# A change to a kernel

A Trainium2 kernel in Tile. Each change is traced through the code before it is run; then its result is given, and at the end why.

## The inputs

From the reference program:

~~~python
D_MODEL = 1024
BATCH = 1
SEQ = 1024
DEPTH = 1
DA_HEADS = 4
DA_QK_DIM = 64
DA_V_DIM = 2 * DA_QK_DIM
DA_QK_WIDTH = DA_HEADS * 2 * DA_QK_DIM
DA_WIDTH = DA_HEADS * DA_V_DIM
DN_HEADS = 4
DN_K_DIM = 128
DN_V_DIM = 128
DN_WIDTH = DN_HEADS * DN_V_DIM
DN_QKV_WIDTH = DN_HEADS * (2 * DN_K_DIM + DN_V_DIM)
CONV_WIDTH = 4
CHUNK = 64
MIX_WIDTH = DA_WIDTH + DN_WIDTH
D_FF = 4 * D_MODEL
Q_BLOCK = 128
EPS = 1e-6
IN_WIDTH = 2 * DA_QK_WIDTH + DA_WIDTH + DN_QKV_WIDTH + DN_WIDTH + 2 * DN_HEADS
SPLIT_1 = DA_QK_WIDTH
SPLIT_2 = SPLIT_1 + DA_QK_WIDTH
SPLIT_3 = SPLIT_2 + DA_WIDTH
SPLIT_4 = SPLIT_3 + DN_QKV_WIDTH
SPLIT_5 = SPLIT_4 + DN_WIDTH
SPLIT_6 = SPLIT_5 + DN_HEADS
kernel_name = "hymba_diffattn_gdn_sqrelu"
_drawn_inputs = setup_inputs
def setup_inputs(seed: int = 0) -> dict:
    key = jax.random.key(seed)
    ks = jax.random.split(key, 20)
    f32 = jnp.float32
    nrm = lambda k, shape, s: jax.random.normal(k, shape, f32) * s
    dt = jnp.exp(jax.random.uniform(ks[12], (DEPTH, DN_HEADS), f32, math.log(1e-3), math.log(1e-1)))
    return {
        "x": jax.random.normal(ks[0], (BATCH, SEQ, D_MODEL), f32),
        "norm1_w": 1.0 + nrm(ks[1], (DEPTH, D_MODEL), 0.02),
        "w_in": nrm(ks[2], (DEPTH, D_MODEL, IN_WIDTH), D_MODEL ** -0.5),
        "lambda_q1": nrm(ks[3], (DEPTH, DA_QK_DIM), 0.1),
        "lambda_k1": nrm(ks[4], (DEPTH, DA_QK_DIM), 0.1),
        "lambda_q2": nrm(ks[5], (DEPTH, DA_QK_DIM), 0.1),
        "lambda_k2": nrm(ks[6], (DEPTH, DA_QK_DIM), 0.1),
        "q_norm_w": 1.0 + nrm(ks[7], (DEPTH, DA_QK_DIM), 0.02),
        "k_norm_w": 1.0 + nrm(ks[8], (DEPTH, DA_QK_DIM), 0.02),
        "da_out_norm_w": 1.0 + nrm(ks[9], (DEPTH, DA_V_DIM), 0.02),
        "conv_w": nrm(ks[10], (DEPTH, CONV_WIDTH, DN_QKV_WIDTH), CONV_WIDTH ** -0.5),
        "A_log": jnp.log(jax.random.uniform(ks[11], (DEPTH, DN_HEADS), f32, 1.0, 16.0)),
        "dt_bias": dt + jnp.log(-jnp.expm1(-dt)),
        "dn_out_norm_w": 1.0 + nrm(ks[13], (DEPTH, DN_V_DIM), 0.02),
        "w_out": nrm(ks[14], (DEPTH, MIX_WIDTH, D_MODEL), MIX_WIDTH ** -0.5),
        "norm2_w": 1.0 + nrm(ks[15], (DEPTH, D_MODEL), 0.02),
        "w_up": nrm(ks[16], (DEPTH, D_MODEL, D_FF), D_MODEL ** -0.5),
        "w_down": nrm(ks[17], (DEPTH, D_FF, D_MODEL), D_FF ** -0.5),
    }
def setup_inputs(seed=0):
    import zlib
    import numpy as np
    out = dict(_drawn_inputs(seed))
    spreads = {}
    factors = {'lambda_q1': 4.156,
     'lambda_k1': 3.019,
     'lambda_q2': 8.0,
     'q_norm_w': 5.334,
     'k_norm_w': 5.876,
     'da_out_norm_w': 5.063,
     'dn_out_norm_w': 7.342,
     'norm2_w': 3.504}
    for name, (base, spread) in spreads.items():
        noise = np.random.default_rng([zlib.crc32(name.encode()), seed]).standard_normal(out[name].shape)
        drawn = base * np.exp(spread * noise) if base else spread * noise
        out[name] = __import__('jax').numpy.asarray(drawn.astype(out[name].dtype))
    for name, factor in factors.items():
        out[name] = (out[name] * factor).astype(out[name].dtype)
    return out
~~~

## The kernel

This version passes the check below. Parts that the changes do not touch are left out, as marked.

~~~python
import math
from contextlib import ExitStack
import concourse.bass as bass
import concourse.tile as tile
from concourse import mybir
from concourse.masks import make_identity
from concourse._compat import with_exitstack
F32 = mybir.dt.float32
F32R = mybir.dt.float32r
BF16 = mybir.dt.bfloat16
AF = mybir.ActivationFunctionType
ALU = mybir.AluOpType
AX = mybir.AxisListType
PSUM = bass.MemoryType.PSUM
DRAM = bass.MemoryType.DRAM
P = 128
SEQ = 1024
DM = 1024
KB = DM // P
NT = SEQ // P
HEADS = 4
DQK = 64
FF = 4096
EPS = 1e-6
LAM_INIT = 0.8 - 0.6 * math.exp(0.0)
UC = 260
MARGIN = 0.25
SCAN_START = 18000.0
MIX_T = 5000.0
MIX_A = 2500.0
DMA_T = 2500.0
AHEAD = 2
class Interleave:
    HOP = 180.0
    def __init__(self):
        self.now, self.held, self.queue, self.turns, self.streams, self.count = 0.0, {}, {}, {}, [], 0
    def add(self, prio, gen, delay=0.0, res=None):
        self.streams.append([prio, self.count, gen, self.now + delay, res])
        self.count += 1
        self.streams.sort(key=lambda x: x[:2])
    def pe(self, ns):
        self.now += ns
    def slot(self, eng, t, ns):
        busy = self.queue.setdefault(eng, [])
        busy[:] = [iv for iv in busy if iv[1] > self.now]
        for a, b in busy:
            if t + ns <= a:
                break
            t = max(t, b)
        busy.append((t, t + ns))
        busy.sort()
        return t + ns
    def chain(self, *ops, start=None):
        t = self.now if start is None else start
        prev = None
        for eng, ns in ops:
            t = self.slot(eng, t + (self.HOP if eng != prev else 0.0), ns)
            prev = eng
        return t + self.HOP + MARGIN * (t - (self.now if start is None else start))
    def hold(self, res, until):
        self.held[res] = until
    def bank(self, name, n=2, at=0.0):
        res = None
        while res != (name, self.turns.get(name, 0) % n):
            res = (name, self.turns.get(name, 0) % n)
            yield at, res
        self.turns[name] = self.turns.get(name, 0) + 1
        self.held[res] = 1e12
        return res
    def run(self):
        while self.streams:
            at = [max(x[3], self.held.get(x[4], 0.0)) for x in self.streams]
            i = next((i for i, t in enumerate(at) if t <= self.now), None)
            if i is None:
                self.now = min(at)
                continue
            x = self.streams[i]
            try:
                x[3], x[4] = next(x[2])
            except StopIteration:
                self.streams.remove(x)
def act(n, accum=False):
    return "S", 55.0 + 0.83 * n + (93.0 if accum else 0.0)
def vec(n, extra=0.0):
    return "V", 68.0 + 1.045 * n + extra
def powr(n):
    return "G", 180.0 + 285.0 * n
# ... lines 88 to 94 left out
):
    nc = tc.nc
    V, S, G, T = nc.vector, nc.scalar, nc.gpsimd, nc.tensor
# ... lines 98 to 103 left out
    const = ctx.enter_context(tc.tile_pool(name="const", bufs=1))
    dram = ctx.enter_context(tc.tile_pool(name="dram", bufs=1, space=DRAM))
    hpool = ctx.enter_context(tc.tile_pool(name="hpool", bufs=1))
    wctx = ctx.enter_context(ExitStack())
    wpool = wctx.enter_context(tc.tile_pool(name="wpool", bufs=1, side="right"))
    whpool = wctx.enter_context(tc.tile_pool(name="whpool", bufs=1, side="right"))
    FORMS = {"wraw": (wpool, [P, 2 * UC], F32, 2), "wL0": (wpool, [P, KB * UC], F32R, 1),
# ... lines 111 to 114 left out
    def laid(tag):
        if tag in ahead:
            return ahead.pop(tag)
        pool, shape, dt, bufs = FORMS[tag]
        return pool.tile(shape, dt, tag=tag, name=tag, bufs=bufs)
    def staged(tag):
        turns[tag] += 1
        return laid(f"{tag}{1 - turns[tag] % 2}")
    smalls = []
    for tag in ("wraw", "wL0", 0, 1, 2, "wL1", "padL", "wH0", "nss", "nr", "nrt", 3, "wH1", "padH"):
        if tag in FORMS:
            ahead[tag] = laid(tag)
        elif tag in range(4):
            smalls.append((wpool, whpool)[tag // 3].tile([P, 32], F32, name=f"small{tag}"))
        else:
            (wpool if tag == "padL" else whpool).tile([P, 8 if tag == "padL" else 80], F32, name=tag)
    zg_d = dram.tile([NT, P, 512], F32, name="zg_d")
    park_d = dram.tile([HEADS, NT, P, 5, P], F32, name="park_d")
    mixn_d = dram.tile([NT, P, 512], F32, name="mixn_d")
    mixa_d = dram.tile([NT, P, 512], F32, name="mixa_d")
    fsx_d = dram.tile([P, 1024], F32, name="fsx_d")
    fsg_d = dram.tile([P, 1024], F32, name="fsg_d")
    qk_d = dram.tile([2, 2, NT, P, 2, 2, P], F32, name="qk_d")
    v_d = dram.tile([2, NT, P, 2, P], F32, name="v_d")
    acc_d = dram.tile([NT, P, DM], F32, name="acc_d")
    ud = {i: dram.tile([FF // 512, P, 2, 512], F32, name=f"ud{i}") for i in range(1, 8)}
    hH = hpool.tile([P, KB, SEQ], F32R, name="hH")
    hL = hpool.tile([P, KB, SEQ], F32R, name="hL")
    def load_unit(src, ranges, k0=0, nk=KB, eng=None, rp=None):
# ... lines 144 to 149 left out
        for k in range(0, nk, st):
            raw = rp.tile([P, 2 * UC], F32, tag="wraw", name="wraw", bufs=8) if rp else laid("wraw")
# ... lines 152 to 159 left out
    def mm3(ps, lh, ll, rh, rl, n):
        for k in range(n):
            T.matmul(ps, lh(k), rh(k), start=(k == 0), stop=False)
            T.matmul(ps, lh(k), rl(k), start=False, stop=False)
            T.matmul(ps, ll(k), rh(k), start=False, stop=(k == n - 1))
    def nat(ps, tb, w, c0, c1, k0=0, nk=KB):
        wh, wl = w
        sl = slice(tb * P, (tb + 1) * P)
        mm3(ps, lambda k: hH[:, k0 + k, sl], lambda k: hL[:, k0 + k, sl],
            lambda k: wh[:, k, c0:c1], lambda k: wl[:, k, c0:c1], nk)
    def trn(ps, w, c0, hf):
        wh, wl = w
        sl = slice(hf * 512, (hf + 1) * 512)
        mm3(ps, lambda k: wh[:, k, c0:c0 + P], lambda k: wl[:, k, c0:c0 + P],
            lambda k: hH[:, k, sl], lambda k: hL[:, k, sl], KB)
    ident = const.tile([P, P], F32, name="ident")
    make_identity(nc, ident)
    neghalf = const.tile([P, 32], F32, name="neghalf")
    V.memset(neghalf, -0.5)
    poshalf = const.tile([P, 4], F32, name="poshalf")
    V.memset(poshalf, 0.5)
    def rstd(o, ss, scale, eps, pool, tag, n):
        t = pool.tile([P, n], F32, tag=tag, name=tag) if pool else laid(tag)
        V.tensor_scalar(t, ss, scale, eps, ALU.mult, ALU.add)
        G.tensor_tensor(o, t, neghalf[:, :n], ALU.pow)
    def to_hT(src, tb, psp, tag, k0=0, nk=KB, keep=None):
        sl = slice(tb * P, (tb + 1) * P)
        for g in range(0, nk, 4):
            ps = psp.tile([P, 512], F32, tag=tag, name="ps_tr")
            for j in range(4):
                T.transpose(ps[:, j * P:(j + 1) * P], src[:, (g + j) * P:(g + j + 1) * P], ident)
            psv = ps.rearrange("p (k t) -> p k t", k=4)
            ks = slice(k0 + g, k0 + g + 4)
            if keep is not None:
                S.copy(keep, psv)
            S.copy(hH[:, ks, sl], psv)
            V.tensor_tensor(hL[:, ks, sl], psv, hH[:, ks, sl].bitcast(F32), ALU.subtract)
    def normed(dst, src, wb, pool):
        sq = pool.tile([P, DM], F32, tag="nsq", name="nsq", bufs=1)
        ss = pool.tile([P, 2], F32, tag="nss", name="nss", bufs=2)
        S.activation(sq, src, AF.Square, accum_out=ss[:, 0:1])
        r = pool.tile([P, 1], F32, tag="nr", name="nr", bufs=2)
        rstd(r, ss[:, 0:1], 1.0 / DM, EPS, pool, "nrt", 1)
        V.scalar_tensor_tensor(dst, src, r, wb, ALU.mult, ALU.mult)
    pctx = ctx.enter_context(ExitStack())
    pj = pctx.enter_context(tc.tile_pool(name="pj", bufs=2, space=PSUM))
    p1ctx = ctx.enter_context(ExitStack())
    ph = p1ctx.enter_context(tc.tile_pool(name="ph", bufs=2, space=PSUM, side="right"))
    pm = p1ctx.enter_context(tc.tile_pool(name="pm", bufs=2, space=PSUM, side="right"))
    pt_ = p1ctx.enter_context(tc.tile_pool(name="pt_", bufs=2, space=PSUM, side="right"))
    spctx = ExitStack()
    sp = spctx.enter_context(tc.tile_pool(name="sp", bufs=1, reuse_waits="tile"))
    n1ctx = ExitStack()
    n1 = n1ctx.enter_context(tc.tile_pool(name="n1", bufs=1, side="right"))
    ab = const.tile([P, NT, 8], F32, name="ab")
    w1b = n1.tile([P, DM], F32, name="w1b")
    v4 = lambda t: t.rearrange("p (c d) -> p c d", d=P)
    def load_x(tb, parts=1):
        xt = n1.tile([P, DM], F32, tag="xt", name="xt", bufs=4)
        for i in range(parts):
            c = slice(i * DM // parts, (i + 1) * DM // parts)
            x_last[0] = nc.sync.dma_start(xt[:, c], x2[tb * P:(tb + 1) * P, c])
        return xt
    x_last = [None]
    def z_unit(u):
        ops = [staged(t).rearrange("p (k c) -> p k c", k=KB) for t in ("wH", "wL")]
        raws = []
        for k in range(0, KB, 2):
            raw = n1.tile([P, 2 * UC], F32, tag="wraw", name="wraw", bufs=8).rearrange("p (k c) -> p k c", k=2)
            nc.sync.dma_start(raw, w_in_v[:, k:k + 2, 3072 + UC * u:3072 + UC * (u + 1)])
            raws.append(raw)
        return ops, raws
    xt0 = load_x(0, 2)
    w1r = n1.tile([KB, P], F32, name="w1r")
# ... lines 234 to 236 left out
    nc.sync.dma_start(w1b, norm1_w.partition_broadcast(P))
    wz.append(z_unit(1))
    w1c = n1.tile([P, KB], F32, name="w1c")
    hF = n1.tile([P, KB, P], F32, name="hF")
    def z_part(tb, u, ps, ks):
        (wh, wl), raws = wz[u]
        sl = slice(tb * P, (tb + 1) * P)
        for k in ks:
            if tb == 0:
                T.matmul(ps[:, :UC], hF[:, k, :], raws[k // 2][:, k % 2, :], start=(k == 0), stop=(k == KB - 1))
                continue
            T.matmul(ps[:, :UC], hH[:, k, sl], wh[:, k, :], start=(k == 0), stop=False)
            T.matmul(ps[:, :UC], hH[:, k, sl], wl[:, k, :], start=False, stop=False)
            T.matmul(ps[:, :UC], hL[:, k, sl], wh[:, k, :], start=False, stop=(k == KB - 1))
    def z_gate(tb, u, ps):
        n = UC if u == 0 else 252
        th = n1.tile([P, UC], F32, tag="zth", name="zth", bufs=2)
        S.activation(th[:, :n], ps[:, :n], AF.Tanh, scale=0.5)
        zg = n1.tile([P, UC], F32, tag="zg", name="zg", bufs=2)
        V.scalar_tensor_tensor(zg[:, :n], th[:, :n], 1.0, ps[:, :n], ALU.add, ALU.mult)
        if u == 1:
            V.tensor_copy(ab[:, tb, :], ps[:, 252:260])
        nc.sync.dma_start(zg_d[tb, :, UC * u:UC * u + n], zg[:, :n])
    def z_round(u, i):
        S.copy(wz[u][0][0][:, 2 * i:2 * i + 2], wz[u][1][i])
    def z_rest(u, i):
        wh, wl = [x[:, 2 * i:2 * i + 2] for x in wz[u][0]]
        V.tensor_tensor(wl, wz[u][1][i], wh.bitcast(F32), ALU.subtract)
    def z_bank():
        return pj.tile([P, 512], F32, tag="pj", name="ps_z")
    hns_ = {}
    def z_norm(tb):
        if tb < NT:
            hns_[tb] = n1.tile([P, DM], F32, tag="hn", name="hn", bufs=2)
            normed(hns_[tb], xts.pop(tb) if tb in xts else load_x(tb), w1b, n1)
    with tc.manual_schedule(engines={T.engine, V.engine, S.engine}):
        ps = ph.tile([P, 512], F32, tag="ph", name="ps_w")
# ... lines 274 to 278 left out
        sq = n1.tile([P, DM], F32, tag="nsq", name="nsq", bufs=1)
        ss = n1.tile([P, 2], F32, tag="nss", name="nss", bufs=2)
# ... lines 281 to 284 left out
        r0 = n1.tile([P, 1], F32, tag="nr", name="nr", bufs=2)
# ... lines 286 to 289 left out
        hn0 = n1.tile([P, DM], F32, tag="hn", name="hn", bufs=2)
        pts = []
        for i, c in enumerate(cuts):
            V.tensor_scalar(hn0[:, c], xt0[:, c], r0, None, ALU.mult)
            pts.append(pt_.tile([P, 512], F32, tag="pt", name="ps_tr"))
# ... lines 295 to 326 left out
    ones = n1.tile([P, P], F32, name="ones")
    V.memset(ones, 1.0)
    identb = const.tile([P, P], BF16, name="identb")
    V.tensor_copy(identb, ident)
    tri = sp.tile([P, P], F32, name="tri")
    G.affine_select(tri, ones, pattern=[[1, P]], compare_op=ALU.is_ge, fill=0.0,
                    base=0, channel_multiplier=-1)
    caus_f = n1.tile([P, P], F32, name="caus_f")
# ... lines 335 to 337 left out
    caus = const.tile([P, P], BF16, name="caus")
# ... lines 339 to 341 left out
    rows = n1.tile([50, P], F32, name="rows")
# ... lines 343 to 346 left out
    pv = const.tile([P, 50], F32, name="pv")
    ps = ph.tile([P, 512], F32, tag="ph", name="ps_pv")
    T.transpose(ps[:, :50], rows, ident[:50, :50])
    V.tensor_copy(pv, ps[:, :50])
    qw = const.tile([P, 1], F32, name="qw")
    V.tensor_scalar(qw, pv[:, 48:49], DQK ** -0.5, None, ALU.mult)
    kw = pv[:, 49:50]
    lamt = n1.tile([P, 4, DQK], F32, name="lamt")
    for i, lv in enumerate((lambda_q1, lambda_k1, lambda_q2, lambda_k2)):
        nc.sync.dma_start(lamt[:, i, :], lv.partition_broadcast(P))
    lamp = n1.tile([P, 2, DQK], F32, name="lamp")
    lamv = lamt.rearrange("p (a b) d -> p a b d", b=2)
    V.tensor_tensor(lamp, lamv[:, :, 0, :], lamv[:, :, 1, :], ALU.mult)
    lams = n1.tile([P, 2], F32, name="lams")
    V.tensor_reduce(lams, lamp, axis=AX.X, op=ALU.add)
    S.activation(lams, lams, AF.Exp)
    nlam = const.tile([P, 1], F32, name="nlam")
    V.tensor_tensor(nlam, lams[:, 1:2], lams[:, 0:1], ALU.subtract)
    V.tensor_scalar(nlam, nlam, -LAM_INIT, None, ALU.add)
    dawb = const.tile([P, P], F32, name="dawb")
    nc.sync.dma_start(dawb, da_out_norm_w.partition_broadcast(P))
    V.tensor_scalar(dawb, dawb, 1.0 - LAM_INIT, None, ALU.mult)
    dnwb = sp.tile([P, P], F32, name="dnwb")
# ... lines 370 to 373 left out
    c32 = lambda name: sp.tile([P, 32], F32, name=name)
    beta, gg, neg_eg, eg, elast, ediff = (c32(n) for n in ("beta", "gg", "neg_eg", "eg", "elast", "ediff"))
    alog = sp.tile([P, 4], F32, name="alog")
    nc.sync.dma_start(alog, A_log.partition_broadcast(P))
    dtb = sp.tile([P, 4], F32, name="dtb")
# ... lines 379 to 385 left out
    ea = sp.tile([P, 4], F32, name="ea")
    S.activation(ea, alog, AF.Exp)
    n32 = lambda name: sp.tile([P, 32], F32, name=name)
# ... lines 389 to 405 left out
    gghr = sp.tile([P, 32], F32R, name="gghr")
    gglr = sp.tile([P, 32], F32R, name="gglr")
# ... lines 408 to 410 left out
    ps = ph.tile([P, 512], F32, tag="ph", name="ps_g")
    T.matmul(ps[:, 0:32], tri, gg, start=True, stop=True)
    T.matmul(ps[:, 32:64], ones, gg, start=True, stop=True)
    cg = sp.tile([P, 64], F32, name="cg")
# ... lines 415 to 422 left out
    sf = s1ctx.enter_context(tc.tile_pool(name="sf", bufs=1, reuse_waits="tile", side="right"))
    sa = s1ctx.enter_context(tc.tile_pool(name="sa", bufs=1, reuse_waits="tile", side="right"))
    ones_s = sf.tile([P, P], F32, name="ones_s")
    G.memset(ones_s, 1.0)
    gt_f = sf.tile([P, P], F32, name="gt_f")
    G.affine_select(gt_f, ones_s, pattern=[[-1, P]], compare_op=ALU.is_gt, fill=0.0,
                    base=0, channel_multiplier=1)
    gt_r = sf.tile([P, P], F32R, name="gt_r")
    V.tensor_copy(gt_r, gt_f)
    blk = sf.tile([P, P], F32, name="blk")
# ... lines 433 to 435 left out
    def ta(name, bufs, dt=F32):
        return sa.tile([P, 512], dt, tag=name, name=name, bufs=bufs)
    ssq, ssk, rq, bp, kds, vsc = smalls + [sp.tile([P, 32], F32, name=n) for n in ("kds", "vsc")]
    def dn_proj(kind):
        base = 1536 + 512 * kind
        for pr in range(2):
            w = load_unit(w_in_v, [(base + 256 * pr, 256)], eng=V)
            for hl in range(2):
                h = 2 * pr + hl
                u = 4 * kind + h
                cp = sa.tile([P, 1028], F32, tag="cp", name="cp", bufs=2)
                G.memset(cp[:, 0:3], 0.0)
                for hf in range(2):
                    ps = pj.tile([P, 512], F32, tag="pj", name="ps_dn")
                    trn(ps, w, hl * P, hf)
                    b = 512 * hf
                    S.copy(cp[:, 3 + b:3 + b + 512], ps)
# ... lines 453 to 465 left out
    def skew(gen):
        prev = None
        for it in gen:
            if prev is not None:
                yield prev
            prev = it
        yield prev
    def park(h, hf, slot, src):
        nc.sync.dma_start(park_d[h, 4 * hf:4 * hf + 4, :, slot, :].rearrange("c p d -> p c d"), v4(src))
    def cols4(t, h, hf):
        return t[:, 8 * h + 4 * hf:8 * h + 4 * hf + 4]
    def bc_col(t):
        return t.unsqueeze(2).broadcast_to([P, 4, P])
    def bc_mask(t):
        return t.unsqueeze(1).broadcast_to([P, 4, P])
    def transposed(src):
        ps = pt_.tile([P, 512], F32, tag="pt", name="ps_t")
        for c in range(4):
            T.transpose(ps[:, c * P:(c + 1) * P], src[:, c * P:(c + 1) * P], ident)
        return ps
    def gram(l, r):
        ps = pm.tile([P, 512], F32, tag="pm", name="ps_m")
        for c in range(4):
            cs = slice(c * P, (c + 1) * P)
            T.matmul(ps[:, cs], l[:, cs], r[:, cs], start=True, stop=True)
        return ps
    dts = {}
    for h in range(HEADS):
        for hf in range(2):
# ... lines 495 to 497 left out
            pse = ph.tile([P, 512], F32, tag="ph", name="ps_e")
            T.matmul(pse, gt_r, rh, start=True, stop=False)
            T.matmul(pse, gt_r, rl, start=False, stop=True)
            dtm = sa.tile([P, 512], F32, name=f"dtm{h}{hf}")
# ... lines 502 to 504 left out
    fx = sf.tile([P, 1024], F32, name="fx")
    fg = sf.tile([P, 1024], F32, name="fg")
    ft = sf.tile([P, 256], F32, name="ft")
# ... lines 508 to 523 left out
    for h, hf, y, th in skew(dn_proj(1)):
# ... lines 525 to 533 left out
        sk = sp.tile([P, 4], F32, tag="sk", name="sk", bufs=2)
        V.tensor_scalar(sk, cols4(ssk, h, hf), 4.0 * EPS, None, ALU.add)
        r2 = sp.tile([P, 4], F32, tag="r2", name="r2", bufs=2)
# ... lines 537 to 539 left out
        L = sp.tile([P, 512], F32, tag="lw", name="lt", bufs=10)
# ... lines 541 to 553 left out
    for i in range(2):
        gb = sf.tile([P, 512], F32, name=f"gb{i}")
        G.memset(gb, 0.0)
        gbs.append(gb)
    W = {}
    def horner(hs, hf):
        pb, z = {}, {}
        for h in hs:
# ... lines 562 to 566 left out
            z[h] = sp.tile([P, 512], F32, tag="lw", name="W", bufs=10)
            V.transpose(z[h], gb)
        for h in hs:
            ps = ph.tile([P, 512], F32, tag="ph", name="ps_p")
# ... lines 571 to 573 left out
            pb[h] = sf.tile([P, 512], F32, tag="pb", name="pb", bufs=2)
            V.tensor_tensor(v4(pb[h])[:, :, 0:96], v4(ps)[:, :, 0:96], bc_mask(blk)[:, :, 0:96], ALU.mult)
        for m in (96, 64, 32):
            for h in hs:
                ps = ph.tile([P, 512], F32, tag="ph", name="ps_h")
# ... lines 579 to 607 left out
    for _ in inverse:
# ... lines 609 to 620 left out
    left = dict(reuse_waits="tile")
    s2ctx = ExitStack()
    pA = s2ctx.enter_context(tc.tile_pool(name="pA", bufs=1, space=PSUM, **left))
    pB = s2ctx.enter_context(tc.tile_pool(name="pB", bufs=1, space=PSUM, **left))
    sb = s2ctx.enter_context(tc.tile_pool(name="sb", bufs=1, **left))
# ... lines 626 to 628 left out
    ae = actx.enter_context(tc.tile_pool(name="ae", bufs=4, **right))
    dctx = ctx.enter_context(ExitStack())
    ap = dctx.enter_context(tc.tile_pool(name="ap", bufs=1, **right))
    sdctx = ExitStack()
    sd = sdctx.enter_context(tc.tile_pool(name="sd", bufs=1, **right))
    px = qctx.enter_context(tc.tile_pool(name="px", bufs=2, space=PSUM, **right))
    scctx = ctx.enter_context(ExitStack())
    qsc = scctx.enter_context(tc.tile_pool(name="qsc", bufs=1, space=PSUM, **right))
    flow = Interleave()
    state = dict(scan=False, da=0, proj=False, xs=0, turned=0, mixed=0, attn=False, free=False, out=False)
    pools, T_ops = {}, []
    tctx, tpctx, pfctx = ExitStack(), ExitStack(), ExitStack()
    HF = (slice(0, 64), slice(64, 128))
    MM, TR = 219.0, 110.0
    def unit_time(eng="G", rate=1230.0):
        done = []
        for i in range(4):
            start = flow.now if i < 2 else done[i - 2]
            done.append(flow.chain(("S", 520.0), (eng, rate), start=start + DMA_T))
        return done
    def scan():
        St = {}
        psA = pA.tile([P, 512], F32, name="ps_A")
        PA = {h: psA[:, h * P:(h + 1) * P] for h in range(HEADS)}
        def load(c):
            pka = sb.tile([P, HEADS, 3, P], F32, tag="pka", name="pka", bufs=2)
            for h in range(HEADS):
                nc.sync.dma_start(pka[:, h], park_d[h, c, :, 0:3, :])
            return pka
        nxt = load(0)
        for c in range(NT):
            pk, rr_, yy = nxt, {}, {}
            if c > 0:
                for h in range(HEADS):
                    T.matmul(PA[h], pk[:, h, 0, :], St[h], start=True, stop=True)
                for h in range(HEADS):
                    i = cidx(h, c)
                    rr_[h] = sb.tile([P, P], F32, tag="sr", name="sr", bufs=4)
# ... lines 667 to 675 left out
            y4 = sb.tile([P, 512], F32, tag="sy", name="sy", bufs=2)
# ... lines 677 to 686 left out
            if c < NT - 1:
                for h in range(HEADS):
                    i = cidx(h, c)
                    Sn = sb.tile([P, P], F32, tag=f"S{h}", name=f"S{h}", bufs=2)
# ... lines 691 to 699 left out
    def scan_out(c, Sold, yy):
        pkb = {}
        for h in range(HEADS):
            pkb[h] = sb.tile([P, 2, P], F32, tag="pkb", name="pkb", bufs=5)
            nc.sync.dma_start(pkb[h], park_d[h, c, :, 3:5, :])
        zgt = sb.tile([P, 512], F32, tag="zgt", name="zgt", bufs=1)
# ... lines 706 to 708 left out
        oc = sb.tile([P, 512], F32, tag="oc", name="oc", bufs=2)
        so = sb.tile([P, 4], F32, tag="so", name="so", bufs=2)
        osq = sb.tile([P, P], F32, tag="osq", name="osq", bufs=1)
        yield flow.now + 2500, "pB"
        if c > 0:
            o1 = pB.tile([P, 512], F32, tag="pB", name="ps_o1")
# ... lines 715 to 720 left out
        o2 = pB.tile([P, 512], F32, tag="pB", name="ps_o2")
# ... lines 722 to 730 left out
        f = sb.tile([P, 4], F32, tag="of", name="of", bufs=2)
# ... lines 732 to 741 left out
        if c == NT - 1:
            s2ctx.close()
            spctx.close()
            mp = ctx.enter_context(tc.tile_pool(name="mp", bufs=1, **left))
# ... lines 746 to 748 left out
            pools["a2"] = bctx.enter_context(tc.tile_pool(name="a2", bufs=1, **left))
            pools["be"] = bctx.enter_context(tc.tile_pool(name="be", bufs=2, **left))
            pools["rsc"] = scctx.enter_context(tc.tile_pool(name="rsc", bufs=1, space=PSUM, **right))
            state["scan"] = True
    def row_tile(name):
        return pools["mp"].tile([P, DM], F32, tag="row", name=name, bufs=8)
    def prefetch_x(after):
        if state["scan"] and state["xs"] < NT:
            tb = state["xs"]
            state["xs"] += 1
            with tc.issue_after(after.ins):
                nc.sync.dma_start(accs[tb], x2[tb * P:(tb + 1) * P, :])
    late, accs = [], {}
    def da_turns():
        for i in range(4 * NT):
# ... lines 764 to 768 left out
            pt = px.tile([P, 512], F32, tag="px", name="ps_qkt")
            T.transpose(pt[:, 0:P], qn[:, 0:P], ident)
            T.transpose(pt[:, P:2 * P], qn[:, P:2 * P], ident)
            qa = sd.tile([P, 2, 256], F32R, tag="qa", name="qa", bufs=2)
# ... lines 773 to 784 left out
    def da_units():
        todo = [(g, kind) for g in range(2) for kind in (1, 0, 2)]
        def unit_w(i):
            g, kind = todo[i]
            return load_unit(w_in_v, [(512 * kind + 256 * g, 256)]), unit_time()
# ... lines 790 to 792 left out
        for i, (g, kind) in enumerate(todo):
            (wh, wl), wt = w
            for tb in range(NT):
                if tb == 0:
                    if i + 1 < len(todo):
                        w = unit_w(i + 1)
                    else:
                        pre.append((load_unit(w_out_v, [(0, 512)], 4, 4), unit_time()))
                sl = slice(tb * P, (tb + 1) * P)
                yield max(freed[n % 2], wt[0] if tb == 0 else 0.0), None
                ps = pj.tile([P, 512], F32, tag="pj", name="ps_qk")
                for k in range(KB):
# ... lines 805 to 807 left out
                    if k % 2 == 1:
                        flow.pe(6 * TR)
                        if k < KB - 1:
                            yield wt[k // 2 + 1], None
                while len(late) > 1:
                    yield flow.now + 50, None
                qn = sd.tile([P, 256], F32, tag="qn", name="qn", bufs=3)
# ... lines 815 to 820 left out
                else:
                    S.copy(qn, ps[:, :256])
                    sq = sd.tile([P, 256], F32, tag="qsq", name="qsq", bufs=1)
                    G.tensor_tensor(sq, qn, qn, ALU.mult)
                    sn = sd.tile([P, 4], F32, tag="sn", name="sn", bufs=2)
                    V.tensor_reduce(sn, sq.rearrange("p (a d) -> p a d", d=DQK), axis=AX.X, op=ALU.add)
                    rn = sd.tile([P, 4], F32, tag="rn", name="rn", bufs=2)
# ... lines 828 to 831 left out
                    t = flow.chain(("G", 620.0), vec(256), vec(4), powr(4), vec(256), start=t - flow.HOP)
                    late.append((g, kind, tb, qn, t))
                n += 1
            if kind == 2:
# ... lines 836 to 842 left out
    def load_head(h, pool):
        KS = []
        for m in range(2):
            k = pool.tile([P, SEQ], F32R, tag=f"KS{m}", name=f"KS{m}")
            nc.sync.dma_start(k.bitcast(F32).rearrange("p (b t) -> p b t", t=P),
                              qk_d[h // 2, 1, :, :, m, h % 2, :].rearrange("b p t -> p b t"))
            KS.append(k)
        return KS
    def load_v(h, pool):
        vt = pool.tile([P, NT, P], F32, tag="vt", name="vt")
        nc.sync.dma_start(vt, v_d[h // 2, :, :, h % 2, :].rearrange("t p e -> p t e"))
        return vt
    def load_q(h, tb):
        qa = ap.tile([P, 2, P], F32R, tag="qa", name="qa", bufs=2)
        qb = ap.tile([P, 2, P], F32R, tag="qb", name="qb", bufs=2)
        src = qk_d[h // 2, 0, tb, :, :, h % 2, :]
        nc.sync.dma_start(qa.bitcast(F32), src)
        nc.sync.dma_start(qb[HF[0]].bitcast(F32), src[HF[1]])
        nc.sync.dma_start(qb[HF[1]].bitcast(F32), src[HF[0]])
        return qa, qb
# ... lines 863 to 865 left out
    def scores():
# ... lines 867 to 872 left out
        for u, (h, tb) in enumerate(order):
# ... lines 874 to 888 left out
            if q is None:
                q = load_q(h, tb)
                yield flow.now + 3000, None
            while len(ready) > (AHEAD if state["scan"] else 0):
                yield flow.now + 100, None
            KS, vt = heads[h]
# ... lines 895 to 898 left out
            pe, ssum = [], ap.tile([P, 2], F32, tag="ssum", name="ssum", bufs=4)
            mx = ap.tile([P, 2], F32, tag="mx", name="mx", bufs=4)
            for m in range(2):
# ... lines 902 to 907 left out
                sc = sc.tile([P, 1024], F32, tag="sc", name="ps_sc")
# ... lines 909 to 920 left out
                e = ep.tile([P, SEQ], F32, tag="pexp", name="pexp")
# ... lines 922 to 925 left out
                flow.hold(name, t)
                pe.append(e)
            ri = ap.tile([P, 2], F32, tag="ri", name="ri", bufs=4)
            V.reciprocal(ri, ssum)
            cf = ap.tile([P, 1], F32, tag="cf", name="cf", bufs=4)
            V.scalar_tensor_tensor(cf, ssum[:, 0:1], nlam, ri[:, 1:2], ALU.mult, ALU.mult)
            V.scalar_tensor_tensor(pe[0][:, :n], pe[1][:, :n], cf, pe[0][:, :n], ALU.mult, ALU.add)
            t = flow.chain(vec(10), vec(1, 60), vec(n, 100), start=t - flow.HOP)
            if u + 1 < len(order) and order[u + 1][0] // 2 < state["da"]:
                q = load_q(*order[u + 1])
            ready.append((h, tb, pe[0], ri, vt, t))
    def values():
        for _ in order:
# ... lines 939 to 942 left out
            for g in range(0, tb + 1, 4):
                r = yield from flow.bank("px")
                ng = min(4, tb + 1 - g)
                pt = px.tile([P, 512], F32, tag="px", name="ps_at")
                for j in range(ng):
                    T.transpose(pt[:, j * P:(j + 1) * P], pe[:, (g + j) * P:(g + j + 1) * P], ident)
                at = ap.tile([P, 512], F32, tag="at", name="at", bufs=2)
                S.copy(at[:, :ng * P], pt[:, :ng * P])
                ats.append(at)
                if g + 4 > tb:
                    ready.pop(0)
# ... lines 954 to 957 left out
            po = px.tile([P, 512], F32, tag="px", name="ps_o")
# ... lines 959 to 961 left out
            om = ap.tile([P, P], F32, tag="om", name="om", bufs=2)
            sq = ap.tile([P, P], F32, tag="osq2", name="osq2", bufs=1)
            so = ap.tile([P, 1], F32, tag="so2", name="so2", bufs=2)
            S.copy(om, po[:, :P])
            S.activation(sq, om, AF.Square, scale=ri[:, 0:1], accum_out=so)
            f = ap.tile([P, 1], F32, tag="of2", name="of2", bufs=2)
# ... lines 968 to 979 left out
    def turn(src, t, tb, k0, keep=None):
        r = yield from flow.bank("px", at=t)
        to_hT(src, tb, px, "px", k0, 4, keep)
        flow.pe(4 * TR)
        t = flow.chain(*[act(512)] * (1 if keep is None else 2), vec(512))
        flow.hold(r, t)
        landed[tb, k0] = t
    stored = {}
    def mixed_at(t):
        return max(stored[t]) if len(stored.get(t, ())) == HEADS else 1e12
    loads = []
    def mix_loads():
        while not (pre and state["scan"]):
            yield flow.now + 200, None
        for i in range(2 * NT):
            t = tiles[i % NT]
            while i >= 2 + state["mixed"] or (i >= NT and mixed_at(t) > flow.now):
                yield flow.now + 50, None
            mt = pools["a2"].tile([P, 512], F32, tag="mt", name="mt", bufs=2)
            nc.sync.dma_start(mt, (mixn_d if i < NT else mixa_d)[t])
            loads.append((mt, flow.now + (MIX_T if i < NT else MIX_A), t, 4 if i < NT else 0))
    def mixed():
        while not state["proj"]:
            yield flow.now + 200, None
        for i in range(2 * NT):
            while not loads:
                yield flow.now + 50, None
            yield from turn(*loads.pop(0))
            state["mixed"] += 1
        while not state["attn"]:
            yield flow.now + 50, None
        scctx.close()
        dctx.close()
        bctx.close()
        pools["tp"] = tp = tpctx.enter_context(tc.tile_pool(name="tp", bufs=1, **left))
        for i in range(3):
            T_ops.append([tp.tile([P, 4, 512], F32R, tag=f"T{i}{x}", name=f"T{i}{x}") for x in "hl"])
        pools["uz"] = tpctx.enter_context(tc.tile_pool(name="uz", bufs=1, **left))
        pools["te"] = te = tctx.enter_context(tc.tile_pool(name="te", bufs=1, **left))
        pools["w2b"] = te.tile([P, DM], F32, name="w2b1")
        nc.sync.dma_start(pools["w2b"], norm2_w.partition_broadcast(P))
        xz = qctx.enter_context(tc.tile_pool(name="xz", bufs=1, space=PSUM, **right))
        banks["X0"] = xz.tile([P, 2, 512], F32, name="X0")
        banks["Y"] = xz.tile([P, 2, 512], F32, name="Y")
        state["free"] = True
    def outproj():
        while not (state["proj"] and state["scan"]):
            yield flow.now + 200, None
        aw = dctx.enter_context(tc.tile_pool(name="aw", bufs=1, **right))
        w2b0 = aw.tile([P, DM], F32, name="w2b0")
        pools["pf"] = pf = pfctx.enter_context(tc.tile_pool(name="pf", bufs=2, space=PSUM, **left))
        def half(kh, w, n, tb):
            sl = slice(tb * P, (tb + 1) * P)
            (wh, wl), wt = w
            r = yield from flow.bank("pf", at=wt[0])
            ps = pf.tile([P, 512], F32, tag="pf", name="ps_op")
            for k in range(4):
                kk = 4 * kh + k
                T.matmul(ps, hH[:, kk, sl], wh[:, k, :], start=(k == 0), stop=False)
                T.matmul(ps, hH[:, kk, sl], wl[:, k, :], start=False, stop=False)
                T.matmul(ps, hL[:, kk, sl], wh[:, k, :], start=False, stop=(k == 3))
                flow.pe(648)
                if k < 3:
                    yield wt[k + 1], None
            a = accs[tb][:, 512 * n:512 * n + 512]
            V.tensor_tensor(a, a, ps, ALU.add)
            t = flow.chain(vec(512))
            flow.hold(r, t)
            return t
        def norm2(tb, pos):
            w2b = pools["w2b"] if state["free"] else w2b0
            hn = ae.tile([P, SEQ], F32, tag="pexp", name="hn2")
# ... lines 1052 to 1111 left out
        ups["ua1"] = tpctx.enter_context(tc.tile_pool(name="ua1", bufs=1, **left))
        banks["X1"] = qctx.enter_context(tc.tile_pool(name="pl", bufs=1, space=PSUM, **left)).tile(
# ... lines 1114 to 1117 left out
    def split(dst, src):
        S.copy(dst[0], src)
        V.tensor_tensor(dst[1], src, dst[0].bitcast(F32), ALU.subtract)
    def keep(tb):
        kept[tb] = row_tile("kept").rearrange("p (h k c) -> p h k c", h=2, k=4)
    def turn_b(hn, t, tb):
        sl = slice(tb * P, (tb + 1) * P)
        for i in range(2):
            r = yield from flow.bank("px", at=t)
            p = px.tile([P, 512], F32, tag="px", name="ps_tr")
# ... lines 1128 to 1134 left out
        t1, t4 = kept[tb + 4][:, 0], kept[tb + 4][:, 1]
        T2, T3, T4 = [[x[:, :, sl] for x in o] for o in T_ops]
        V.tensor_tensor(t1, s1, t1, ALU.subtract)
        split((hH[:, k1, sl], hL[:, k1, sl]), t1)
        flow.chain(vec(512), act(512), vec(512), start=t)
        def first():
            V.tensor_tensor(s1, s2, s1, ALU.subtract)
            S.copy(hH[:, k2, sl], s2)
        def second():
            V.tensor_tensor(hL[:, k2, sl], s2, hH[:, k2, sl].bitcast(F32), ALU.subtract)
            V.tensor_tensor(s2, s2, t1, ALU.subtract)
        held_back.append((first, second, lambda: split(T2, s2), lambda: V.tensor_tensor(t4, t4, s2, ALU.subtract),
                          lambda: split(T3, s1), lambda: split(T4, t4)))
    def backs():
        while len(normed_at) < NT:
            d = next((d for d in sorted(hns) if hns[d][1] <= flow.now), None)
            if d is None or not state["free"]:
# ... lines 1152 to 1163 left out
    def feed():
        while len(kept) == 4 and len(raws) < 4 and 4 + len(raws) in normed2:
            i = len(raws)
            t = row_tile("raw").rearrange("p (k c) -> p k c", k=4)
            c = 256 * (i // 2)
            nc.sync.dma_start(t, w_up_v[:, (k1, k2)[i % 2], c:c + 256])
            raws.append(t)
    def first_ops(g):
        ops = []
        for tag, ks in (("wH", k1), (("wL", "wH")[g], k2)):
            o = staged(tag)
            o = o[:, :2048].rearrange("p (a k c) -> p a k c", a=2, k=4)
            for p in range(2):
# ... lines 1177 to 1180 left out
                split((o[:, 0, :, cs], o[:, 1, :, cs]), raw)
            ops.append((o[:, 0], o[:, 1]))
        return ops
    def prod_up(ps, op, p, h, start, stop):
        cs = slice(p * P, p * P + P)
        for k in range(4):
            T.matmul(ps, op[0][:, k, cs], h[0][:, k, :], start=start and k == 0, stop=False, skip_group_check=True)
            T.matmul(ps, op[0][:, k, cs], h[1][:, k, :], start=False, stop=False, skip_group_check=True)
            T.matmul(ps, op[1][:, k, cs], h[0][:, k, :], start=False, stop=stop and k == 3, skip_group_check=True)
            yield k
    H_OPS = {1: (hH[:, k1, tok1], hL[:, k1, tok1]), 2: (hH[:, k2, tok1], hL[:, k2, tok1]),
             3: (hH[:, k2, tok2], hL[:, k2, tok2]), 5: (hH[:, k1, tok2], hL[:, k1, tok2])}
    def up_first():
        while not state["free"] or len([d for d in normed_at if d < 4]) < 4:
            yield flow.now + 50, None
        wu, wt = pools["wu"]
        yield max(normed_at[d] for d in range(4)), None
        for g in range(2):
            for i in range(2):
# ... lines 1200 to 1203 left out
                else:
                    while len(normed_at) < NT:
                        yield flow.now + 50, None
                    bank = banks["Z"] = [px.tile([P, 512], F32, tag="px", name=f"Z{p}") for p in range(2)]
# ... lines 1208 to 1220 left out
    def read_first():
        a0 = pools["uz"].tile([P, 2, 512], F32, tag="ua0", name="ua0")
        S.copy(a0, banks["X0"])
        V.tensor_tensor(a0, a0, banks["Y"], ALU.add)
        act2(a0)
        nc.sync.dma_start(ud[1][0], a0)
        u[0] = {"a": a0}
    def act2(t, src=None):
        S.activation(t, t if src is None else src, AF.Relu)
        S.activation(t, t, AF.Square)
# ... lines 1231 to 1241 left out
    feed()
    assert len(raws) == 4
    seam = ctx.enter_context(ExitStack())
    seam.enter_context(tc.manual_schedule(engines={T.engine, V.engine, S.engine}))
    actx.close()
    wctx.close()
    octx = ctx.enter_context(ExitStack())
    octx.enter_context(tc.tile_pool(name="pad", bufs=1, **right)).tile([P, 40], F32, name="pad")
    op_ = octx.enter_context(tc.tile_pool(name="op", bufs=1, **right))
    for name, side, tags in (("ur0", left, []), ("up0", right, ["ud", "c", "s3"]),
                             ("up1", right, ["b", "s4"])):
        pool = (tpctx if side is left else octx).enter_context(tc.tile_pool(name=name, bufs=1, **side))
        ups.update((tag, pool) for tag in tags)
        if not tags:
            ur0 = pool.tile([P, 4, 512], F32, name="ur0")
    ups["ua0"] = pools["uz"]
    X = [banks["X0"], banks["X1"]]
    Y, Z = banks["Y"], banks["Z"]
    H_OPS.update({6: T_ops[0], 7: T_ops[1], 4: T_ops[2]})
    NG = FF // 512
    CH = {1: "a", 2: "b", 5: "c", 6: "c", 3: "b", 7: "c", 4: "d"}
    WS = {5: ("c", "c", "d", ALU.add), 6: ("c", "c", "a", ALU.subtract), 3: ("b", "b", "c", ALU.subtract),
          7: ("c", "d", "c", ALU.subtract)}
    w = {0: dict(zip("abcd", raws))}
    def load_w(g, names):
        if g < NG:
            u.setdefault(g, {})
            for n in names:
                i = "abcd".index(n)
                c = 512 * g + 256 * (i // 2)
                t = row_tile("raw").rearrange("p (k c) -> p k c", k=4)
                nc.sync.dma_start(t, w_up_v[:, (k1, k2)[i % 2], c:c + 256])
                w.setdefault(g, {})[n] = t
    def operand(src):
        o = [op_.tile([P, 4, 256], F32R, tag="op", name="op", bufs=5) for _ in range(2)]
        split(o, src)
        return o
    def u_tile(g, n):
        tag = f"ua{g % 2}" if n == "a" else "ud" if n == "d" else n
        u[g][n] = ups[tag].tile([P, 2, 512], F32, tag=tag, name=tag, bufs=2 if n == "d" else 1)
        return u[g][n]
    puts = [[]]
    def put(g, n, i):
        puts[-1].append((ud[i][g], u[g][n]))
    def flush(keep):
        while len(puts) > keep:
            for d, t in puts.pop(0):
                nc.sync.dma_start(d, t)
    early = {}
    def combine(g, i):
        dst, l, r, op = WS[i]
        V.tensor_tensor(w[g][dst], w[g][l], w[g][r], op)
    def rounded(g, i):
        early[g, i] = [op_.tile([P, 4, 256], F32R, tag="op", name="op", bufs=5) for _ in range(2)]
        S.copy(early[g, i][0], w[g][CH[i]])
    def rest(g, i):
        o = early[g, i]
        V.tensor_tensor(o[1], w[g][CH[i]], o[0].bitcast(F32), ALU.subtract)
    def held(stage, tbs=range(4)):
        for i in tbs:
            held_back[i][stage]()
    held(0, [0, 1])
    held(1, [0, 1])
    held(2, [0, 1])
    combine(0, 5)
    rounded(0, 5)
    held(0, [2, 3])
    held(1, [2])
    rest(0, 5)
    held(1, [3])
    read_first()
    combine(0, 6)
    rounded(0, 6)
    combine(0, 3)
    held(2, [2, 3])
    rest(0, 6)
    combine(0, 7)
    held(3)
    def product(g, i):
        if i in WS and (g, i) not in early:
            combine(g, i)
        x, last = X[g % 2], g == NG - 1
        if i == 2:
            bank = Z
# ... lines 1326 to 1330 left out
        else:
            bank = [x[:, p] for p in range(2)]
        o = early.pop((g, i), None) or (operand(w[g][CH[i]]) if g > 1 or i > 2 else None)
        for p in range(2) if o else ():
            for _ in prod_up(bank[p], o, p, H_OPS[i], i in (1, 2, 5) or (i == 4 and last), i in (2, 3, 4)):
# ... lines 1336 to 1378 left out
    def step(g, i):
        puts.append([])
        product(g, i)
        flush(2)
# ... lines 1383 to 1401 left out
    ur = ctx.enter_context(tc.tile_pool(name="ur", bufs=1, **right))
# ... lines 1403 to 1406 left out
    NK = FF // 2048
# ... lines 1408 to 1411 left out
    urs = [ur0] + [ur.tile([P, 4, 512], F32, name=f"ur{i}") for i in range(1, 4)]
    wds = [{} for _ in range(NK)]
    W_AT = dict(a=(0, lo), b=(0, hi), d=(1, hi), c=(1, lo))
    halves = [(kg, i, s) for kg in range(NK) for i in (1, 5, 6, 3, 7, 2, 4) for s in range(2)]
    def dn_raw(kg, n, s):
        h, cs = W_AT[n]
        if n == "c":
            t = ur.tile([P, 4, 512], F32, tag=f"c{s}", name="dw")
        else:
            t = pools["tp"].tile([P, 4, 512], F32, tag=f"T{'abd'.index(n)}{'hl'[s]}", name="dw")
        for g in range(2):
            ins = nc.sync.dma_start(t[:, 2 * g:2 * g + 2], w_dn[:, 2 * kg + s, g, h, :, cs])
        wds[kg].setdefault(n, []).append(t)
        return ins
    def u_raw(m):
        if m < len(halves):
            kg, i, s = halves[m]
            g0 = 4 * kg + 2 * s
            return nc.sync.dma_start(urs[max(m - 1, 0) % 4].rearrange("p (g q) t -> p g q t", g=2),
                                     ud[i][g0:g0 + 2].rearrange("g p q t -> p g q t"))
    def load_acc():
        for tb in tiles:
            nc.sync.dma_start(accs[tb], acc_d[tb])
    def split4(dst, src):
        for j in (0, 2):
            split([x[:, j:j + 2] for x in dst], src[:, j:j + 2])
# ... lines 1438 to 1477 left out
        def both(dst, l, r):
            for s in range(2):
                V.tensor_tensor(wd[dst][s], wd[l][s], wd[r][s], ALU.subtract)
# ... lines 1481 to 1501 left out
_INS = ['x', 'norm1_w', 'w_in', 'lambda_q1', 'lambda_k1', 'lambda_q2', 'lambda_k2', 'q_norm_w', 'k_norm_w',
        'da_out_norm_w', 'conv_w', 'A_log', 'dt_bias', 'dn_out_norm_w', 'w_out', 'norm2_w', 'w_up', 'w_down']
_OUTS = [((1, 1024, 1024), 'float32')]
def kernel(**inputs):
# ... lines 1506 to 1512 left out
    for name in _INS:
        a = _np.ascontiguousarray(inputs[name])
        arrays[f"in_{name}_dram"] = a
        args.append(nc.dram_tensor(f"in_{name}_dram", a.shape, _mybir.dt.from_np(a.dtype), kind="ExternalInput").ap())
    for i, (shape, dtype) in enumerate(_OUTS):
        dt = _mybir.dt.from_np(_np.dtype(dtype))
        args.append(nc.dram_tensor(f"out_{i}_dram", shape, dt, kind="ExternalOutput").ap())
    with _tile.TileContext(nc, schedule_with_timeline_sim=True) as tc:
        tile_hymba_layer(tc, *args)
    r = _run(nc, [arrays], core_ids=[0])
    got = tuple(r.results[0][f"out_{i}_dram"] for i in range(len(_OUTS)))
    return got[0]
~~~

## The check

Each version is built for the chip and then run in the instruction-level simulator with its race detector on. The run must end, and the outputs must be finite and agree with the reference within bounds. A version can fail by a data race, a semaphore race, a deadlock, NaN or inf, wrong values, a read of memory that it has not written, or a refusal by the build. The simulator fills memory that was never written with NaN and refuses most reads of bytes that still belong to an earlier tile. Tile gives a tile its slot at its first write; tiles of one tag take their slots in the order in which the code first writes them, while other ready work may be reordered; a deadlock over slots is found when the kernel is built.

## Change 1, to the kernel above

~~~diff
--- before.py
+++ after.py
@@ -1013,7 +1013,8 @@
         bctx.close()
         pools["tp"] = tp = tpctx.enter_context(tc.tile_pool(name="tp", bufs=1, **left))
         for i in range(3):
-            T_ops.append([tp.tile([P, 4, 512], F32R, tag=f"T{i}{x}", name=f"T{i}{x}") for x in "hl"])
+            T_ops.append([tp.tile([P, 2176], F32R, tag=f"T{i}{x}", name=f"T{i}{x}")[:, s:s + 2048].rearrange(
+                "p (k t) -> p k t", k=4) for x, s in zip("hl", ((4, 8), (1, 2), (16, 12))[i])])
         pools["uz"] = tpctx.enter_context(tc.tile_pool(name="uz", bufs=1, **left))
         pools["te"] = te = tctx.enter_context(tc.tile_pool(name="te", bufs=1, **left))
         pools["w2b"] = te.tile([P, DM], F32, name="w2b1")
@@ -1272,8 +1273,15 @@
                 t = row_tile("raw").rearrange("p (k c) -> p k c", k=4)
                 nc.sync.dma_start(t, w_up_v[:, (k1, k2)[i % 2], c:c + 256])
                 w.setdefault(g, {})[n] = t
+    SHIFTS = (0, 1, 2, 3, 4, 5, 6, 8, 10, 12, 14, 16, 20, 24, 28, 32, 40, 48, 56, 64, 72, 80, 96, 112)
+    made = [0]
+    def op_pair():
+        n, k = made[0], len(SHIFTS)
+        made[0] += 1
+        return [op_.tile([P, 1152], F32R, tag="op", name="op", bufs=5)[:, s:s + 1024].rearrange("p (k c) -> p k c", k=4)
+                for s in (SHIFTS[n % k], SHIFTS[(7 * n + 3) % k])]
     def operand(src):
-        o = [op_.tile([P, 4, 256], F32R, tag="op", name="op", bufs=5) for _ in range(2)]
+        o = op_pair()
         split(o, src)
         return o
     def u_tile(g, n):
@@ -1292,7 +1300,7 @@
         dst, l, r, op = WS[i]
         V.tensor_tensor(w[g][dst], w[g][l], w[g][r], op)
     def rounded(g, i):
-        early[g, i] = [op_.tile([P, 4, 256], F32R, tag="op", name="op", bufs=5) for _ in range(2)]
+        early[g, i] = op_pair()
         S.copy(early[g, i][0], w[g][CH[i]])
     def rest(g, i):
         o = early[g, i]
~~~

### Trace

1. The hunks, in order.
 - Hunk 1, in `mixed()`: the six `T{i}{x}` tiles of pool `tp` (left) go from `[P, 4, 512]` to `[P, 2176]`. `T_ops` now holds 2048-element views at offsets 4/8, 1/2 and 16/12.
 - Hunk 2, after `load_w`: new names `SHIFTS`, `made` and `op_pair`. The tiles of tag `op` in pool `op` (right, 5 slots) go from 1024 to 1152 elements, and two views at drawn offsets are returned. `operand` takes its pair from it.
 - Hunk 3, `rounded`: the same replacement.
 No PSUM bank, semaphore or DRAM index is altered.

2. Bounds of the T views. The largest offset is 16, and 16 + 2048 = 2064, within 2176. The comprehension zips "hl" with the pair selected by `[i]`, so i=0 gives h at 4 and l at 8, i=1 gives 1 and 2, and i=2 gives 16 and 12. `rearrange("p (k t) -> p k t", k=4)` restores `[P, 4, 512]`, so `x[:, :, sl]` in `turn_b` and the `H_OPS` entries 6, 7 and 4 index as before. Every reader goes through the same view as its writer.

3. Bounds of the op views. The largest shift is 112, and 112 + 1024 = 1136, within 1152. Call n=0 takes shifts 0 and `SHIFTS[3]` = 3. Call n=1 takes 1 and `SHIFTS[10]` = 14. A late call, n=23, takes `SHIFTS[23]` = 112 and `SHIFTS[164 % 24]` = `SHIFTS[20]` = 72. Both members come from separate tile calls, so they never overlap. `(k c)` with k=4 gives `[P, 4, 256]`, the shape that `split`, `rest` and `prod_up` use.

4. Can an odd shift be illegal? The operands are 4-byte F32R, and every shift moves the start by a multiple of 4 bytes. The Trainium skill's SBUF page requires a start at a multiple of the element size, and that is met for ScalarE, VectorE and TensorE alike. Partitions still come from dim 0 only.

5. Unwritten tails: is any element outside the views read? `split` writes `dst[0]` and `dst[1]` over the whole view; `rounded` plus `rest` write both members. Matmuls read `op[0][:, k, cs]` and `op[1][:, k, cs]` inside the view. For T, `held_back` fills the views through `split(T2, s2)`, `split(T3, s1)` and `split(T4, t4)`, by column slice `sl`. The margins have no reader in the printed code.

6. Slot order. `op_pair` makes two tiles per call, as did the old comprehension, still with `bufs=5`. In `rounded`, the first member is written by `S.copy` and the second later by `rest`; that order is unchanged. In `dn_raw` a `[P, 4, 512]` tile asks for the same tags `T0h` and so on; tiles of one tag may differ in size, with the slot sized to the largest. That is 8704 bytes instead of 8192, and the later tile fits in it. No new ordering question arises.

7. Space is next. Hunk 1 adds 128 × 4 = 512 bytes to each of six tags: 3072 bytes per partition on the left. Hunk 2 adds 512 × 5 = 2560 bytes on the right. The question is whether the layout has that much room. The skill gives 224 KiB less 16 KiB of descriptor scratch, about 208 KiB usable, or 212992 bytes.

8. First tight moment: `mixed()` after `dctx.close()` and `bctx.close()`, with `actx` and `wctx` still open, since they close only at `actx.close()` and `wctx.close()` after the flow. Left side, old sizes:
 - `hpool`: hH and hL, 2 × 32768 = 65536.
 - `mp`: `row`, 8 × 4096 = 32768.
 - `tp`: 6 × 8192 = 49152.
 - `uz`: `ua0` 4096.
 - `te`: `w2b1`, at least 4096.
 - `const`: ident 512, neghalf 128, poshalf 32, ab 256, identb 256, caus 256, pv 224, qw 32, nlam 32, dawb 512 = 2240, taking 32-byte rounding.
 The sum is 157888.

9. Right side at the same moment:
 - `wpool`: `wraw` 2 × 2080 = 4160 by the printed FORMS entry, wL0 and wL1 2 × 8320 = 16640, three smalls 384, padL 32, which is 21216.
 - `whpool`: wH0 and wH1 16640 (the shape is taken from `z_unit`'s rearrange and its `UC` columns; the FORMS lines are partly left out), small3 128, padH 320, which is 17088.
 - `ae`: `pexp` 4 × 4096 = 16384.
 The sum is 54688, with a few tens to hundreds of bytes more for nss, nr and nrt.

10. Old total: 157888 + 54688 = 212576 against about 208 KiB, so the passing version fits with about 250 bytes to spare, less the small tags. New total: 212576 + 3072 = 215648, which is about 2800 bytes over. Do these really coexist? `w2b1` is read by `norm2` through `pools["w2b"] if state["free"]`, while `norm2` takes its `hn2` from `ae`; and `up_first` with `first_ops` still uses the `wH`/`wL` buffers after `state["free"]`. `te` is opened after `tp` on the same side, so it lies beyond the enlarged T tiles. That T slots are bound at first write does not shrink the pool's region.

11. Second tight moment, the seam. Left: 2240 + 65536 + 32768 + 49152 + `uz` 4096 + `ua1` 4096 + `ur0` 8192 = 166080. Right: `pad` 160, `op` 5 × 4096 = 20480, `ud` 2 × 4096, `c` 4096, `b` 4096, which is 37024. That is 203104 without `s3` and `s4`. With 4096 each, as the neighbouring tiles have, it is 211296; the growth of 5632 gives 216928, again over. Step 10 rests mostly on printed sizes.

12. Weighing. Views, alignment, coverage and slot order all close. The space does not: the kernel already filled the partition almost to the byte when `te` opened beside `ae`, and nothing in the diff gives any back. Allocation fails while the kernel is being built, before any instruction runs. The remaining doubt is the exact usable size and the left-out FORMS lines. The forecast is a refusal by the build for lack of SBUF space.

Verdict before the run: the build refuses it (chance of passing: 11 in 100).

### Result

The version was refused by the build.

~~~text
ValueError: Not enough space for pool "te" with 4 kb per partition, max_allocated=0 in MemoryType.SB. There was 1 kb per partition left
  Pool allocated at kernel.py:1019
  line 1529, in kernel: tile_hymba_layer(tc, *args)
~~~

## Trying a fix

Steps 7 and 10 found it: the six `T{i}{x}` tiles grew by 3072 bytes, so `te`, asking 4 kb at line 1019, meets 1 kb. Margins should match their offsets; `padH` can yield 320 bytes. Step 11's `op` growth likely overfills the seam, so its largest shifts must shrink too.

~~~diff
--- before.py
+++ after.py
@@ -122,5 +122,5 @@
         return laid(f"{tag}{1 - turns[tag] % 2}")
     smalls = []
-    for tag in ("wraw", "wL0", 0, 1, 2, "wL1", "padL", "wH0", "nss", "nr", "nrt", 3, "wH1", "padH"):
+    for tag in ("wraw", "wL0", 0, 1, 2, "wL1", "padL", "wH0", "nss", "nr", "nrt", 3, "wH1"):
         if tag in FORMS:
             ahead[tag] = laid(tag)
@@ -1014,5 +1014,5 @@
         pools["tp"] = tp = tpctx.enter_context(tc.tile_pool(name="tp", bufs=1, **left))
         for i in range(3):
-            T_ops.append([tp.tile([P, 2176], F32R, tag=f"T{i}{x}", name=f"T{i}{x}")[:, s:s + 2048].rearrange(
+            T_ops.append([tp.tile([P, 2048 + s], F32R, tag=f"T{i}{x}", name=f"T{i}{x}")[:, s:s + 2048].rearrange(
                 "p (k t) -> p k t", k=4) for x, s in zip("hl", ((4, 8), (1, 2), (16, 12))[i])])
         pools["uz"] = tpctx.enter_context(tc.tile_pool(name="uz", bufs=1, **left))
@@ -1274,10 +1274,10 @@
                 nc.sync.dma_start(t, w_up_v[:, (k1, k2)[i % 2], c:c + 256])
                 w.setdefault(g, {})[n] = t
-    SHIFTS = (0, 1, 2, 3, 4, 5, 6, 8, 10, 12, 14, 16, 20, 24, 28, 32, 40, 48, 56, 64, 72, 80, 96, 112)
+    SHIFTS = (0, 1, 2, 3, 4, 5, 6, 8, 10, 12, 14, 16, 20, 24, 28, 32, 40)
     made = [0]
     def op_pair():
         n, k = made[0], len(SHIFTS)
         made[0] += 1
-        return [op_.tile([P, 1152], F32R, tag="op", name="op", bufs=5)[:, s:s + 1024].rearrange("p (k c) -> p k c", k=4)
+        return [op_.tile([P, 1064], F32R, tag="op", name="op", bufs=5)[:, s:s + 1024].rearrange("p (k c) -> p k c", k=4)
                 for s in (SHIFTS[n % k], SHIFTS[(7 * n + 3) % k])]
     def operand(src):
~~~

With 32-byte rounding the T tiles grow by 256 bytes, less than the 320 that the unread `padH` gives back, so `te` and the later `ua1` should fit. Five `op` slots grow by 800 bytes; together that is 1056 against about 1500 free at the seam, if `s3` and `s4` take 4096 each. The pools stacked above `whpool` move by 320 bytes, which changes which tiles overlap. A pass is likely, with the seam as the main doubt. Chance of passing: 77 in 100.

The patched version passed the check.

The run confirms that the pools fit and the outputs pass; the patched version was not run on a chip. The patch cures the fault. All T offsets stay; `SHIFTS` drops from 24 entries to 17 and its largest from 112 to 40. `padH` is given up too. The need to cut `op` rests on the count at the seam, with 4096 bytes each for `s3` and `s4`. The need to drop `padH` rests on the count at `te`: 256 bytes of T growth against about 250 less `nss`, `nr` and `nrt`.

## Why change 1 failed

The deciding rule, that pools open together must fit in one partition, comes from the build's message; the usable size is the one that the Trainium skill's SBUF page gives. Before the change, the T tiles were exactly as large as their contents, and that protected these lines: about 250 bytes were spare, less a few small tags, so a growth of 3072 bytes had to be paid for elsewhere.

On a chip. The build refuses this version, so no program exists and nothing reaches a chip.

The trace in hindsight. The verdict was right, and steps 8 to 10 decided it; recounted, both sums hold. Step 9 rested on left-out `FORMS` lines and uncounted small tags, and the refusal bears out the total. Step 11's overflow rested on guessed 4096-byte `s3` and `s4` and was never reached. With those guesses, `op` at 1152 alone gives 211296 + 2560 = 213856, likely about 1000 over. The patched version counts 211296 + 256 + 800 = 212352 there, and its pass agrees with that.

To carry over. When tiles are padded in a kernel that already fills its partition, multiply the growth by tags and slots, and sum every pool still open on both sides at each later pool opening, not only where the padded pool itself opens.
